# A change to a kernel

A Trainium2 kernel in Tile. Each change is traced through the code before it is run; then its result is given, and at the end why.

## The inputs

From the reference program:

~~~python
D_MODEL = 1024
BATCH = 1
SEQ = 512
DEPTH = 1
CTX_LEN = 256
GRID_W = 64
NORM_EPS = 1e-6
RW_HEAD = 64
RW_HEADS = D_MODEL // RW_HEAD
RW_DIM = RW_HEADS * RW_HEAD
RW_DECAY_LORA = 64
RW_AAA_LORA = 64
RW_GATE_LORA = 128
RW_GN_EPS = 64e-5
RW_COLS = 3 * RW_DIM + 2 * RW_DECAY_LORA + 2 * RW_AAA_LORA + RW_GATE_LORA
RW_SPLITS = (RW_DIM, 2 * RW_DIM, 3 * RW_DIM, 3 * RW_DIM + 2 * RW_DECAY_LORA, 3 * RW_DIM + 2 * RW_DECAY_LORA + 2 * RW_AAA_LORA)
SSM_DIM = 2 * D_MODEL
SSM_HEAD = 64
SSM_HEADS = SSM_DIM // SSM_HEAD
SSM_GROUPS = 4
SSM_HPG = SSM_HEADS // SSM_GROUPS
SSM_STATE = 128
SSM_CONV = 5
SSM_CHUNK = 128
SSM_BC = SSM_GROUPS * SSM_STATE
SSM_CONV_DIM = SSM_DIM + 2 * SSM_BC
SSM_COLS = SSM_DIM + SSM_CONV_DIM + 2 * SSM_HEADS
GATE_COLS = 2 * D_MODEL
N_IN = RW_COLS + SSM_COLS + GATE_COLS
IN_SPLITS = (RW_COLS, RW_COLS + SSM_COLS)
N_EXPERTS = 16
EXPERT_FF = 1024
EC_CAPACITY = 2
F32 = jnp.float32
kernel_name = 'hybrid_rwkv7_mamba2_ec_moe_dit_block'
~~~

## The kernel

This version passes the check below. Parts that the changes do not touch are left out, as marked.

~~~python
import itertools
import math
from contextlib import ExitStack
import concourse.bass as bass
import concourse.tile as tile
from concourse import mybir
F32 = mybir.dt.float32
F32R = mybir.dt.float32r
BF = mybir.dt.bfloat16
I32 = mybir.dt.int32
AF = mybir.ActivationFunctionType
OP = mybir.AluOpType
AX = mybir.AxisListType
PSUM = bass.MemoryType.PSUM
DRAM = bass.MemoryType.DRAM
D = 1024
SEQ = 512
CTX = 256
TOK = CTX + SEQ
KT = D // 128
NCOL = 64
ROWS = SEQ // NCOL
# ... lines 23 to 43 left out
ST = (0, 0, 2, 2, 2, 2, 2, 2, 1, 1, 0, 0, 0, 0, 0, 0)
# ... lines 45 to 72 left out
def rows128(ap):
# ... lines 74 to 76 left out
    return bass.AP(tensor=ap.tensor, offset=ap.offset, ap=[[128, n // 128], [1, 128]])
class Block:
    def __init__(self, tc, A, out):
        self.tc, self.nc, self.A, self.out = tc, tc.nc, A, out
    def consts(self, ctx):
        tc, nc, A = self.tc, self.nc, self.A
# ... lines 83 to 96 left out
    def params(self, stage, ps, tag, g):
# ... lines 98 to 100 left out
        for name, ap in g:
            rows = rows128(ap)
            n = rows.shape[0]
            nc.sync.dma_start(stage[r:r + n, :], rows)
# ... lines 105 to 108 left out
        pt = ps.tile([128, 512], F32, name="pt", tag=tag, bufs=4)
# ... lines 110 to 114 left out
    def rsqrt(self, pool, dst, src, scale, eps):
# ... lines 116 to 119 left out
        nc.vector.tensor_scalar(v, src, scale, eps, op0=OP.mult, op1=OP.add)
# ... lines 121 to 125 left out
        nc.vector.tensor_scalar(w, w, -0.5, 1.5, op0=OP.mult, op1=OP.add)
        nc.vector.tensor_mul(dst, y, w)
    def ada_rows(self, pool, psum, condT, g, m, tag, bufs):
        nc, A = self.nc, self.A
# ... lines 130 to 148 left out
        rows = pool.tile([128, 512], F32, name="adarow", tag="adarow", bufs=1)
        nc.scalar.activation(rows, ps, AF.Copy)
        return rows
    def mod_T(self, psum, rows, tag, bufs):
        nc = self.nc
        pt = psum.tile([128, 4, 4, 32], F32, name="modT", tag=tag, bufs=bufs)
        for b in range(4):
            nc.tensor.transpose(pt[:, b].rearrange("p q r -> p (q r)"), rows[:, b * 128:(b + 1) * 128], self.ident)
        return pt
    def phase0(self, hl, hc):
        tc, nc, A, c = self.tc, self.nc, self.A, self.c
        self.hlH = hl.tile([128, KT, SEQ], F32R, name="hlH")
        self.hlL = hl.tile([128, KT, SEQ], F32R, name="hlL")
        self.hcH = hc.tile([128, KT, CTX], F32R, name="hcH")
        self.hcL = hc.tile([128, KT, CTX], F32R, name="hcL")
        self.P = P = {}
        with tc.tile_pool(name="p0", bufs=1) as p, tc.tile_pool(name="p0p", bufs=1, space=PSUM) as ps:
# ... lines 166 to 188 left out
            nc.vector.tensor_scalar(self.muc[:, 0, :], self.muc[:, 0, :], -1.0, 1.0, op0=OP.mult, op1=OP.add)
# ... lines 190 to 210 left out
            rows = self.finish(ada)
            self.first = [self.load_w(3072, 128)]
            mt = self.mod_T(ps, rows, "ada", 1)
# ... lines 214 to 216 left out
            for r in range(2):
# ... lines 218 to 222 left out
                nc.vector.scalar_tensor_tensor(self.modAB[:, r, 0], self.modAB[:, r, 0], 1.0, P["npre1"],
                                               op0=OP.add, op1=OP.mult)
            for kt in range(KT):
                for r, t0, nt, H, L in both:
                    m = [self.modAB[:, r, i, kt:kt + 1] for i in range(2)]
                    x = xT[:, kt, cut[r]]
                    nc.vector.tensor_scalar(H[:, kt, :], x, *m, op0=OP.mult, op1=OP.add)
                    nc.scalar.activation(x, x, AF.Identity, bias=m[1], scale=m[0])
# ... lines 231 to 233 left out
    def late_params(self, pool, ps):
        A = self.A
        stage = pool.tile([128, 776], F32, name="stage", tag="t1", bufs=2)[:, :128]
        self.finish(self.params(stage, ps, "ra", [
            ("npre2", A["norm2_pre"]), ("w0", A["rw_w0"]), ("a0", A["rw_a0"]), ("kk", A["rw_kk"]), ("ka", A["rw_ka"]),
            ("rk", A["rw_rk"]), ("lnw", A["rw_ln_w"]), ("lnb", A["rw_ln_b"]), ("cb", A["ssm_conv_b"]), ("snorm", A["ssm_norm"])]))
# ... lines 240 to 263 left out
    def inproj_g(self, n, ctx, w):
# ... lines 265 to 267 left out
        pc = self.ip.tile([128, CTX], F32, name="pc", tag="ip", bufs=self.ipb) if ctx else None
        for j, (w_, H) in enumerate(((hi, 0), (hi, 1), (lo, 0))):
            x = (self.hlL, self.hcL) if H else (self.hlH, self.hcH)
            for kt in range(KT):
# ... lines 272 to 274 left out
                if ctx:
                    nc.tensor.matmul(pc[:n], w_[:, kt, :n], x[1][:, kt, :], **e)
                    yield CTX
        return pl, pc
    def shift(self, dst, off, pl, pc, blk):
# ... lines 280 to 282 left out
        if pc is not None:
            parts.append((dst[:, 0:CTX], pc, CTX))
        for o, ps, n in parts:
            nc.scalar.activation(o, ps, AF.Copy, scale=c0)
            nc.vector.scalar_tensor_tensor(o[:, 1:], ps[:, :n - 1], m0, o[:, 1:], op0=OP.mult, op1=OP.add)
            nc.vector.scalar_tensor_tensor(o[:, :n - 1], ps[:, 1:], m1, o[:, :n - 1], op0=OP.mult, op1=OP.add)
# ... lines 289 to 292 left out
    def masks(self):
        nc, c = self.nc, self.c
        with self.tc.tile_pool(name="mk", bufs=1) as m:
# ... lines 296 to 302 left out
            nc.vector.tensor_scalar(df[64:128], df[64:128], 64.0, None, op0=OP.add)
            nc.vector.tensor_copy(sf, si[:, 0:64])
            nc.vector.tensor_scalar(sf[64:128], sf[64:128], -64.0, None, op0=OP.add)
# ... lines 306 to 316 left out
    def setup1(self, pool, tp):
        nc, A, c, P = self.nc, self.A, self.c, self.P
# ... lines 319 to 323 left out
        nc.vector.tensor_scalar(self.ka1, P["ka"], -1.0, 1.0, op0=OP.mult, op1=OP.add)
# ... lines 325 to 352 left out
    def lora_in(self, pool):
# ... lines 354 to 357 left out
        self.shift(xw, CTX, pl, pc, 24)
# ... lines 359 to 362 left out
        self.shift(xa, CTX, pl, pc, 25)
# ... lines 364 to 380 left out
    def dt_in(self, pool):
# ... lines 382 to 384 left out
        nc.scalar.activation(t[:, 0:CTX], pc[:64], AF.Copy)
        nc.scalar.activation(t[:, CTX:].rearrange("p (c r) -> p r c", r=ROWS),
                             pl[:64].rearrange("p (r c) -> p r c", r=ROWS), AF.Copy)
        nc.sync.dma_start(self.dtd, t)
    def conv(self, pool, b, w):
# ... lines 390 to 394 left out
        if ctx:
            nc.scalar.activation(u[:, 2:2 + CTX], pc, AF.Copy)
        nc.scalar.activation(u[:, 262:774].rearrange("p (c r) -> p r c", r=ROWS),
                             pl.rearrange("p (r c) -> p r c", r=ROWS), AF.Copy)
# ... lines 399 to 401 left out
        nc.scalar.activation(acc[:, s:s + n], u[:, s:s + n], AF.Identity, bias=P["cb"][:, b:b + 1], scale=cw[:, b, 0:1])
        for k in range(1, 5):
            e = nc.gpsimd if k in CONVP else nc.vector
            for s0, n0 in cuts:
                e.scalar_tensor_tensor(acc[:, s0:s0 + n0], u[:, s0 + k:s0 + k + n0], cw[:, b, k:k + 1], acc[:, s0:s0 + n0],
                                       op0=OP.mult, op1=OP.add)
        nc.scalar.activation(sg[:, s:s + n], acc[:, s:s + n], AF.Sigmoid)
        nc.vector.tensor_mul(acc[:, s:s + n], acc[:, s:s + n], sg[:, s:s + n])
        if ctx:
            nc.gpsimd.dma_start(self.xd[b][:, 0:CTX], acc[:, 0:CTX])
        nc.gpsimd.dma_start(self.xd[b][:, CTX:], acc[:, 260:772])
    def zgate(self, pool, b, w, tag="zg", bufs=1):
# ... lines 414 to 417 left out
        if z:
            nc.scalar.activation(t, pl, AF.Tanh, scale=0.5)
            nc.vector.scalar_tensor_tensor(t, t, 1.0, pl, op0=OP.add, op1=OP.mult)
            nc.gpsimd.dma_start(self.zd[b], t)
# ... lines 422 to 458 left out
    def rw_in(self, pool, z):
# ... lines 460 to 466 left out
        for j, (x, p) in enumerate(blocks):
# ... lines 468 to 470 left out
            else:
# ... lines 472 to 475 left out
                self.shift(t[-1], CTX if x else 0, pl, pc, x + p)
# ... lines 477 to 518 left out
    def two(self, ps):
        return ps.tile([128, SEQ], F32, name="ra", tag="ra"), ps.tile([128, CTX], F32, name="rac", tag="ra")
    def rw_head(self, pool, ps, p, f):
# ... lines 522 to 551 left out
        nc.tensor.matmul(pl, self.bones, sq[:, CTX:], start=True, stop=True)
        nc.tensor.matmul(pc, self.bones, sq[:, :CTX], start=True, stop=True)
        nc.vector.tensor_scalar(rn[:, CTX:], pl, 1e-12, None, op0=OP.max)
        nc.vector.tensor_scalar(rn[:, :CTX], pc, 1e-12, None, op0=OP.max)
        nc.scalar.activation(rn, rn, AF.Ln)
        nc.scalar.activation(rn, rn, AF.Exp, scale=-0.5)
# ... lines 558 to 560 left out
    def rw_elem(self, pool, ps, p, d, f):
# ... lines 562 to 567 left out
        def low(i, bias):
# ... lines 569 to 571 left out
            for q, c in ((pl, slice(CTX, TOK)), (pc, slice(0, CTX))):
# ... lines 573 to 575 left out
            nc.scalar.activation(o[:, CTX:], pl, AF.Tanh, bias=bias, scale=0.5)
            nc.scalar.activation(o[:, :CTX], pc, AF.Tanh, bias=bias, scale=0.5)
            if HE[i]:
                nc.scalar.activation(o, o, AF.Identity, bias=self.half, scale=0.5)
            else:
                nc.vector.tensor_scalar(o, o, 0.5, 0.5, op0=OP.mult, op1=OP.add)
# ... lines 582 to 584 left out
        if d == 0:
            nc.vector.tensor_tensor_scan(s, self.smask, s, 0.0, OP.mult, OP.add)
        else:
            nc.vector.tensor_tensor_scan(s[:, ::-1], self.smask, s[:, ::-1], 0.0, OP.mult, OP.add)
# ... lines 589 to 592 left out
        nc.scalar.activation(E[:, :, now], ch(s), AF.Exp, scale=-C0)
        IE = tile(TOK, "IE")
        nc.scalar.activation(IE, s, AF.Exp, scale=C0)
# ... lines 596 to 611 left out
        nc.scalar.activation(a, a, AF.Identity, scale=P["ka"][:, p:p + 1], bias=self.ka1[:, p:p + 1])
# ... lines 613 to 615 left out
        if d == 0:
            nc.scalar.activation(ksum, ke[:, CTX:], AF.Copy)
        else:
            nc.vector.tensor_add(ksum, ksum, ke[:, CTX:])
        return AR, BK
    def rw_bonus(self, pool, ps, p):
# ... lines 622 to 627 left out
        nc.vector.tensor_mul(ksum, v[:, CTX:], pb)
        nc.gpsimd.dma_start(self.bond[p], ksum)
    def rw_products(self, pool, ps, p, d, AR, BK, f, t2, last=False):
# ... lines 631 to 639 left out
        Xs = [pool.tile([128, 20, 64], F32, name="X", tag="X", bufs=2) for _ in range(2)]
        for u0, m in ((0, 1), (4, 2), (8, 2)):
# ... lines 642 to 650 left out
            for a, X in enumerate(Xs):
                o = X[:, 4:20].rearrange("p (x u) t -> p u x t", x=2)[:, u0 - 4:u0] if m > 1 else X[:, 0:4, None]
                nc.vector.tensor_mul(o, pa[a], self.mk[:, d, None, 0:m].to_broadcast([128, 4, m, 64]))
            f()
            f()
        for a, X in enumerate(Xs):
            xs = X.rearrange("q (g u) t -> q g (u t)", u=2)
            for b in range(2):
                q = 2 * d + b
                nc.sync.dma_start(self.d1[p % 3][:, 24 * q + 12 * a:24 * q + 12 * a + 12, :],
                                  X[32 * q:32 * q + 32, 0:12, 32 * b:32 * b + 32])
            nc.sync.dma_start(self.d3[p % 3][d, :, 12 * a:12 * a + 12], X[64 * d:64 * d + 32, 0:12, 32:64])
# ... lines 663 to 677 left out
    def tri(self, pool, p):
# ... lines 679 to 686 left out
        for s in range(14, -1, -1):
            n, r = 15 - s, slice(s + 1, 16)
            prv = prod(2 * n * n).rearrange("p (h c t) -> p h c t", h=2, t=n)
            nc.vector.tensor_mul(prv, T[:, :, r, r], Ad[:, 0:2, s, r][:, :, None, :].to_broadcast([96, 2, n, n]))
            nc.vector.reduce_sum(T[:, :, r, s], prv, axis=AX.X)
# ... lines 692 to 698 left out
        for c in range(0, 16, 2):
            n = c + 2
            prv = prod(32 * n).rearrange("p (c s t) -> p c s t", c=2, s=16)
            nc.vector.tensor_mul(prv, T[:, 1, c:c + 2, 0:n][:, :, None, :].to_broadcast([96, 2, 16, n]),
                                 Ad[:, 2, :, 0:n][:, None].to_broadcast([96, 2, 16, n]))
            nc.vector.reduce_sum(W[:, c:c + 2], prv, axis=AX.X)
            if c % 4:
                yield
        for s in range(0, 16, 2):
            n = 16 - s
            prv = prod(32 * n).rearrange("p (c s x) -> p c s x", c=16, s=2)
            nc.vector.tensor_mul(prv, W[:, :, s:16][:, :, None, :].to_broadcast([96, 16, 2, n]),
                                 U[:, s:s + 2, s:16][:, None].to_broadcast([96, 16, 2, n]))
            nc.vector.reduce_sum(Tf[:, 16:32, s:s + 2], prv, axis=AX.X)
# ... lines 713 to 717 left out
    def tri2(self, pool, ps, tag, p):
# ... lines 719 to 745 left out
        for u0 in (0, 12):
            px = ps.tile([128, 12, 32], F32, name="py", tag=tag)
# ... lines 748 to 791 left out
    def scan(self, pool, ps, p, side):
# ... lines 793 to 801 left out
        for s in range(12):
# ... lines 803 to 809 left out
            if s == 3:
                for h in range(2):
                    y.append(ps.tile([128, 2, 256], F32, name=f"py{h}", tag="y", bufs=2))
# ... lines 813 to 821 left out
                nc.scalar.activation(R, pr, AF.Copy)
            else:
                nc.vector.tensor_copy(R, pr)
            if p == 0:
                next(side, None)
            if s < 11:
                pn = ctile()
                for d in range(2):
                    mm(pn[H[d]], self.ident[H[d], H[d]], SV[H[d], :, d, j], True, False)
            if s >= 4:
                for r, a, d in every:
                    mm(part(r, a, d), SV[H[d], r, d, j, a], RT[H[d], r, a, j], False, False)
            self.feed(self.hop)
            pq = ctile()
            for r, a, d in every:
                mm(pq[H[d], r, a], TT[H[d], r, a, j], R[H[d], r, a])
            nc.vector.tensor_copy(SV[H[0], :, 0, j], pq[H[0]])
            nc.scalar.activation(SV[H[1], :, 1, j], pq[H[1]], AF.Copy)
            if p == 0:
                next(side, None)
            self.feed(self.hop)
            if s < 11:
                for r, a, d in every:
                    mm(pn[H[d], r, a], BT[:, r, d, j, a], SV[:, r, d, j, a], False, True)
                for d in range(2):
                    o = SV[H[d], :, d, j + 1] if j < 1 else nxt[0][H[d], :, d, 0]
                    nc.vector.tensor_mul(o, pn[H[d]], self.PC[H[d], 2 * p:2 * p + 2, :, s:s + 1].to_broadcast([64, 2, 2, 64]))
            if s >= 4:
                for r, a, d in every:
                    mm(part(r, a, d), SV[:, r, d, j, a], RB[:, r, d, a, j], False, True)
            for _ in range(SS if p == 0 else 1):
                next(side, None)
            self.feed(self.hop)
        return y
    def rw_out(self, pool, ps, pp, py):
        nc, P = self.nc, self.P
        tile = lambda tag, bufs=1: pool.tile([128, SEQ], F32, name=tag, tag=tag, bufs=bufs)
        psum = lambda: ps.tile([128, SEQ], F32, name="po", tag="A", bufs=1)
        half = lambda t: t.rearrange("p (h t) -> p h t", h=2)
        ys = pool.tile([128, 2, 2, 256], F32, name="oy", tag="oy", bufs=1)
        for h in range(2):
            nc.scalar.activation(ys[:, h], py[h], AF.Copy)
        yield
        for r in range(2):
            p, y = 2 * pp + r, ys[:, :, r]
            bon = tile("obon")
            nc.sync.dma_start(bon, self.bond[p])
            lg = pool.tile([128, 128], F32, name="lg", tag="lg", bufs=1)
            nc.sync.dma_start(lg, self.A["rw_g2"][0][:, p * 128:(p + 1) * 128])
            yield
            pm = psum()
            nc.tensor.matmul(half(pm), self.bones, y, start=True, stop=True)
            dv = tile("od")
            nc.vector.scalar_tensor_tensor(half(dv), half(pm), -1.0 / 64, y, op0=OP.mult, op1=OP.add)
            nc.scalar.activation(y, half(dv), AF.Square)
            yield
            pv = psum()
            nc.tensor.matmul(half(pv), self.bones, y, start=True, stop=True)
            sd = tile("osd")
            nc.scalar.activation(sd, pv, AF.Ln, bias=self.gneps, scale=1.0 / 64)
            nc.scalar.activation(sd, sd, AF.Exp, scale=-0.5)
            nc.vector.tensor_mul(dv, dv, sd)
            nc.scalar.activation(dv, dv, AF.Identity, bias=P["lnb"][:, p:p + 1], scale=P["lnw"][:, p:p + 1])
            nc.vector.tensor_add(dv, dv, bon)
            yield
            pg = psum()
            nc.tensor.matmul(pg, lg, self.xg, start=True, stop=True)
            nc.vector.tensor_mul(dv, dv, pg)
            hl = pool.tile([128, 2, SEQ], F32R, name="ohl", tag="ohl", bufs=1)
            nc.scalar.activation(hl[:, 0], dv, AF.Copy)
            nc.vector.tensor_sub(hl[:, 1], dv, hl[:, 0].bitcast(F32))
            nc.gpsimd.dma_start(self.yad[p], hl.bitcast(F32))
    def ssd_setup(self, sp, p, ps):
        nc, A = self.nc, self.A
        self.sp = sp
        sel = self.sel = sp.tile([128, 64], F32R, name="sel")
        nc.vector.tensor_add(sel, self.ident[:, 0:64], self.ident[:, 64:128])
        self.fore = sp.tile([128, 4, 128], I32, name="fore")
        self.ncumT = sp.tile([128, 4, 64], F32, name="ncumT")
        jp = self.columns(self.ncumT.rearrange("p c h -> p (c h)"))
# ... lines 902 to 912 stand in the diff
        self.sfT = sp.tile([128, 6, 64], F32, name="sfT")
        self.dec = sp.tile([128, 4, 64], F32, name="dec")
        T = lambda n: p.tile([64, TOK], F32, name=n)
        x, u, w, s2, q = (T(f"dt{i}") for i in range(5))
        nc.sync.dma_start(x, self.dtd)
        prm = p.tile([64, 2], F32, name="dtprm")
        nc.sync.dma_start(prm[:, 0:1], A["ssm_dt_bias"][0].rearrange("d h -> (d h)")[:, None])
        nc.sync.dma_start(prm[:, 1:2], A["ssm_a_log"][0].rearrange("d h -> (d h)")[:, None])
        na = p.tile([64, 1], F32, name="dtna")
        nc.scalar.activation(na, prm[:, 1:2], AF.Exp)
        nc.vector.tensor_scalar(na, na, -1.0, None, op0=OP.mult)
        nc.vector.tensor_scalar(x, x, prm[:, 0:1], None, op0=OP.add)
        nc.scalar.activation(u, x, AF.Abs)
        nc.scalar.activation(u, u, AF.Exp, scale=-1.0)
        nc.vector.tensor_scalar(w, u, 2.0, None, op0=OP.add)
        nc.vector.reciprocal(w, w)
        nc.vector.tensor_mul(u, u, w)
        nc.vector.tensor_mul(s2, u, u)
        nc.vector.tensor_scalar(q, s2, 2.0 / 17, 2.0 / 15, op0=OP.mult, op1=OP.add)
        for k in (13, 11, 9, 7, 5, 3, 1):
            nc.vector.tensor_mul(q, q, s2)
            nc.vector.tensor_scalar(q, q, 2.0 / k, None, op0=OP.add)
        nc.vector.tensor_mul(q, q, u)
        dt = q
        nc.vector.scalar_tensor_tensor(dt, x, 0.0, q, op0=OP.max, op1=OP.add)
        da = u
        nc.vector.tensor_scalar(da, dt, na, None, op0=OP.mult)
        m128 = w
        nc.gpsimd.memset(m128, 1.0)
        nc.vector.memset(m128[:, CTX:].rearrange("p (c t) -> p c t", t=128)[:, :, 0:1], 0.0)
        cum, opp = x, s2
        hf, hb = slice(0, 32), slice(32, 64)
        L, C = slice(CTX, TOK), slice(0, CTX)
        def scan(o, h, t, back):
            r = slice(None, None, -1) if back else slice(None)
            nc.vector.tensor_tensor_scan(o[h, t][:, r], m128[h, t], da[h, t][:, r], 0.0, OP.mult, OP.add)
        scan(cum, hf, L, False)
        scan(cum, hb, L, True)
        scan(opp, hf, L, True)
        scan(opp, hb, L, False)
        scan(opp, hf, C, True)
        scan(opp, hb, C, False)
        nc.vector.tensor_sub(opp, opp, da)
        nc.scalar.activation(opp, opp, AF.Exp)
        nc.vector.tensor_mul(opp, opp, dt)
        nc.vector.tensor_copy(self.CH[0:64], cum[:, L])
        nc.vector.tensor_sub(self.CH[64:128], cum[:, L], self.CH[0:64].bitcast(F32))
        end = p.tile([64, 4], F32, name="dtend")
        cc = cum[:, L].rearrange("p (c t) -> p c t", t=128)
        nc.vector.tensor_copy(end[hf], cc[hf, :, 127])
        nc.vector.tensor_copy(end[hb], cc[hb, :, 0])
        yield
        tile = lambda n: ps.tile([128, n, 64], F32, name="dtp", tag="A", bufs=1)
        pt = tile(4)
        for c in range(4):
            nc.tensor.transpose(pt[:, c], cum[:, CTX + 128 * c:CTX + 128 * c + 128], self.ident[0:64, 0:64])
        nc.scalar.activation(self.ecumT, pt, AF.Exp)
        nc.vector.tensor_scalar(self.ncumT, pt, -1.0, None, op0=OP.mult)
        yield
        pt = tile(4)
        for c in range(4):
            nc.tensor.transpose(pt[:, c], dt[:, CTX + 128 * c:CTX + 128 * c + 128], self.ident[0:64, 0:64])
        nc.vector.tensor_copy(self.dtT, pt)
        ln = self.sfT[:, 0:4]
        nc.vector.tensor_scalar(ln, self.dtT, 1e-37, None, op0=OP.max)
        nc.scalar.activation(ln, ln, AF.Ln)
        nc.vector.tensor_add(self.ncumT, self.ncumT, ln)
        yield
        pt = tile(6)
        for c in range(6):
            nc.tensor.transpose(pt[:, c], opp[:, 128 * c:128 * c + 128], self.ident[0:64, 0:64])
        nc.vector.tensor_copy(self.sfT, pt)
        yield
        pt = tile(4)
        for c in range(4):
            nc.tensor.matmul(pt[:, c], end[:, c:c + 1].to_broadcast([64, 128]), self.ident[0:64, 0:64], start=True, stop=True)
        nc.scalar.activation(self.dec, pt, AF.Exp)
    hd = staticmethod(lambda t: t.rearrange("p (e v) -> p e v", v=64))
    def per_head(self, t, i, d, g):
        return t[:, i, d * 32 + 8 * g:d * 32 + 8 * g + 8][:, :, None].to_broadcast([128, 8, 64])
    def ssd_prep(self, pool, ps, g):
        nc, hd = self.nc, self.hd
        any_ps = lambda: ps.tile([128, 512], F32, name="sps", tag="sps", bufs=2)
        Bc = pool.tile([128, TOK], F32, name="Bc", tag="Bc", bufs=1)
        nc.sync.dma_start(Bc, self.xd[16 + g])
        Cc = pool.tile([128, SEQ], F32, name="Cc", tag="Cc", bufs=1)
        nc.sync.dma_start(Cc, self.xd[20 + g][:, CTX:])
        xc = pool.tile([128, 4, TOK], F32, name="xc", tag="xc", bufs=1)
        for b in range(4):
            nc.sync.dma_start(xc[:, b], self.xd[4 * g + b])
        xt = pool.tile([128, 6, 512], F32, name="xt", tag="xt", bufs=2)
        Bt = pool.tile([128, 6, 128], F32, name="Bt", tag="Bt", bufs=1)
        cb = pool.tile([128, 512], F32, name="cb", tag="cb", bufs=2)
        yi = pool.tile([128, 4, 512], F32, name="yi", tag="yi", bufs=2)
        self.sg[g] = xt, cb, yi
        cd = pool.tile([128, 4, 9], F32, name="cd", tag="cd", bufs=1)
        yield 0
        for i0, n in ((0, 4), (4, 2)):
            pt = any_ps()
            for i in range(n):
                nc.tensor.transpose(pt[:, i * 128:i * 128 + 128], Bc[:, (i0 + i) * 128:(i0 + i) * 128 + 128], self.ident)
            nc.scalar.activation(Bt[:, i0:i0 + n].rearrange("p i n -> p (i n)"), pt[:, :n * 128], AF.Copy)
            yield 512 * n
        for i in range(6):
            pt = any_ps()
            for b in range(4):
                nc.tensor.transpose(pt[:, b * 128:b * 128 + 128], xc[:, b, i * 128:i * 128 + 128], self.ident)
            nc.scalar.activation(xt[:, i], pt, AF.Copy)
            yield 2048
        pt = any_ps()
        for c in range(4):
            nc.tensor.matmul(pt[:, c * 128:c * 128 + 128], Bc[:, CTX + c * 128:CTX + c * 128 + 128], Cc[:, c * 128:c * 128 + 128],
                             start=True, stop=True)
        nc.scalar.activation(cb, pt, AF.Copy)
        t = pool.tile([128, 512], F32, name="xs", tag="xs", bufs=3).rearrange("p (c t) -> p c t", c=4)
# ... lines 1028 to 1033 stand in the diff
            hs = pool.tile([128, 4, 512], F32, name="hs", tag="hs", bufs=1)
            xss = []
            scaled = lambda i: self.ssd_scaled(pool, xt, i, d, g)
            xss = [scaled(0), scaled(1)]
            pt = any_ps()
            for i in range(2):
                nc.tensor.matmul(pt, Bt[:, i], xss[i], start=i == 0, stop=i == 1)
                xss.append(scaled(2 + cs[i]))
                yield 2048
            nc.scalar.activation(hs[:, cs[0]], pt, AF.Copy)
            for k in range(3):
                c, cn = cs[k], cs[k + 1]
                pt = any_ps()
                nc.tensor.matmul(pt, Bt[:, 2 + c], xss[2 + k], start=True, stop=True)
                if k == 0:
                    xss.append(scaled(2 + cs[2]))
                nc.vector.tensor_mul(hd(hs[:, cn]), hd(hs[:, c]), self.per_head(self.dec, c, d, g))
                nc.vector.tensor_add(hs[:, cn], hs[:, cn], pt)
                yield 2048
            for k in range(4):
                c = cs[k]
                pt = any_ps()
                nc.tensor.matmul(pt, Cc[:, c * 128:c * 128 + 128], hs[:, c], start=True, stop=True)
                if d == 0:
                    nc.vector.tensor_mul(hd(yi[:, c]), hd(pt), self.per_head(self.ecumT, c, d, g))
                else:
                    t = pool.tile([128, 512], F32, name="xs", tag="xs", bufs=3)
                    nc.vector.tensor_mul(hd(t), hd(pt), self.per_head(self.ecumT, c, d, g))
                    nc.vector.tensor_add(yi[:, c], yi[:, c], t)
                    t = pool.tile([128, 512], F32, name="xs", tag="xs", bufs=3)
                    nc.vector.tensor_mul(hd(t), hd(xt[:, 2 + c]), cd[:, c, 0:8, None].to_broadcast([128, 8, 64]))
                    nc.vector.tensor_add(yi[:, c], yi[:, c], t)
                yield 2048
    def ssd_scaled(self, pool, xt, i, d, g):
        xs = pool.tile([128, 512], F32, name="xs", tag="xs", bufs=3)
        self.nc.vector.tensor_mul(self.hd(xs), self.hd(xt[:, i]), self.per_head(self.sfT, i, d, g))
        return xs
    def ssd_main(self, pool, ps, g, prep):
        nc, P = self.nc, self.P
        xt, cb, yi = self.sg[g]
        units = [(b, i) for b in range(4) for i in range(2)]
# ... lines 1075 to 1097 stand in the diff
                             skip_group_check=True)
            for c in range(4):
                nc.tensor.matmul(py[:, c], yi[:, c, b * 128:b * 128 + 128], self.ident, start=False, stop=False,
                                 skip_group_check=True)
            for c in range(4):
                for i in range(2):
# ... lines 1104 to 1110 stand in the diff
                front(*units[n + 1])
            self.weave(prep, self.prepc)
            self.feed(self.hop)
            if i:
                back(b)
        if prep is not None:
            self.weave(prep, 1 << 30)
    def weave(self, gen, cols):
        while gen is not None and cols > 0:
            n = next(gen, None)
            if n is None:
# ... lines 1122 to 1134 stand in the diff
            sq = pool.tile([128, SEQ], F32, name="y2s", tag="y2s", bufs=1)
            nc.scalar.activation(sq, y, AF.Square)
            nc.vector.tensor_add(self.sqs, self.sqs, sq)
        hl = pool.tile([128, 2, SEQ], F32R, name="yhl", tag="yhl", bufs=1)
        w = P["snorm"][:, B:B + 1]
        nc.scalar.activation(hl[:, 0], y, AF.Copy, scale=w)
        nc.vector.scalar_tensor_tensor(hl[:, 1], y, w, hl[:, 0].bitcast(F32), op0=OP.mult, op1=OP.subtract)
        nc.sync.dma_start(self.ybd[B], hl.bitcast(F32))
    def ssd_norm(self, pool, ps):
        nc = self.nc
        self.rsb = self.sqs
        tile = lambda: ps.tile([128, 512], F32, name="pss", tag="sps", bufs=2)
        pss = tile()
        for i in range(4):
            nc.tensor.matmul(pss[:, i:i + 1], self.sqs[:, i * 128:i * 128 + 128], self.ones[:, 0:1], start=True, stop=True)
        rs = pool.tile([128, 4], F32, name="nrs")
        self.rsqrt(pool, rs, pss[:, 0:4], 1.0 / 2048, 4 * EPS)
        yield
        pss = tile()
        for i in range(4):
            nc.tensor.matmul(pss[:, i * 128:i * 128 + 128], rs[:, i:i + 1].to_broadcast([128, 128]), self.ident, start=True, stop=True)
        nc.vector.tensor_copy(self.rsb, pss)
    def load_ya(self, pool):
        ya = []
        for tag, n, bufs in (("xc", 3, 1), ("hs", 2, 1), ("xt", 3, 2)):
            t = pool.tile([128, n, 2, SEQ], F32R, name="ya_" + tag, tag=tag, bufs=bufs)
            p = len(ya)
            for i in range(n):
                self.nc.gpsimd.dma_start(t[:, i], self.yad[p + i])
            ya += [t[:, i] for i in range(n)]
        self.ya = ya
    def project_a(self, ob, g, w):
        nc = self.nc
        nc.scalar.activation(g, g, AF.Sigmoid)
        po = self.ip.tile([128, SEQ], F32, name="pl", tag="ip", bufs=self.ipb)
        for j, (x, h) in enumerate(((0, 0), (0, 1), (1, 0))):
            for k in range(8):
                nc.tensor.matmul(po, w[x][:, k], self.ya[k][:, h], start=k + j == 0, stop=k == 7 and j == 2)
                yield SEQ
        nc.vector.tensor_mul(g, g, po)
        nc.sync.dma_start(self.tad[ob], g)
    def merge(self, hl, pool, ps):
        nc, A = self.nc, self.A
        yb = {}
        def load_y(k):
            yb[k] = pool.tile([128, 2, SEQ], F32R, name="yb", tag="yb", bufs=5)
            nc.gpsimd.dma_start(yb[k], self.ybd[k])
        ta, g = {}, {}
        def load_g(ob):
            ta[ob] = pool.tile([128, SEQ], F32, name="ta", tag="ta", bufs=4)
            nc.sync.dma_start(ta[ob], self.tad[ob])
            g[ob] = pool.tile([128, SEQ], F32, name="gt", tag="gt", bufs=4)
            nc.sync.dma_start(g[ob], self.gd[8 + ob])
            nc.scalar.activation(g[ob], g[ob], AF.Sigmoid)
            nc.vector.tensor_mul(g[ob], g[ob], self.rsb)
        W = A["proj_b"][0].rearrange("(k p) n -> p k n", p=128)
        w = {}
        def load_k(k):
            own = [pool.tile([128, 1, 1024], F32R, name="wk" + n, tag="wk" + n, bufs=16 - KH) for n in "hl"] if k >= KH else (None, None)
            raw = pool.tile([128, 1, 1024], F32, name="kraw", tag="kraw", bufs=2) if k else None
            w[k] = [t[:, 0] for t in self.split_w(W[:, k:k + 1], 1024, *own, m=1, raw=raw)]
        wo = [hl.tile([128, KT, 512], F32R, name=f"wo{i}", tag=t) for i, t in enumerate(("hlH", "hlL"))]
        self.wo = [wo, self.wq]
        Wo = A["w_out"][0].rearrange("(k p) n -> p k n", p=128)
        def load_o(j):
            h, k = divmod(j, 4)
            ks = slice(2 * k, 2 * k + 2)
            raw = pool.tile([128, 2, 512], F32, name="oraw", tag="oraw", bufs=ORB)
            self.split_w(Wo[:, ks, 512 * h:512 * h + 512], 512, *(x[:, ks] for x in self.wo[h]), m=2, raw=raw)
        po = [None] * 8
        def mm(obs, k):
            if k == 0:
                for ob in obs:
                    po[ob] = ps.tile([128, 512], F32, name="mp", tag="mp", bufs=8)
            for lo in range(2):
                for ob in obs:
                    for h in range(2 - lo):
                        nc.tensor.matmul(po[ob], w[k][lo][:, ob * 128:ob * 128 + 128], yb[k][:, h], start=k + h + lo == 0,
                                         stop=k == 15 and lo == 1)
        def out(ob):
# ... lines 1215 to 1242 left out
    def merge_out(self, hl, pool, ps):
        nc, A = self.nc, self.A
# ... lines 1245 to 1266 left out
        def rsqrt2(dst, ss):
            v, y = tile(1, "rv", 2), tile(1, "ry", 2)
            nc.vector.tensor_scalar(ss[:, 0:1], ss[:, 0:1], ss[:, 1:2], 1.0 / D, op0=OP.add, op1=OP.mult)
            nc.scalar.activation(y, ss[:, 0:1], AF.Sqrt, bias=self.eps)
            nc.vector.tensor_scalar(v, ss[:, 0:1], EPS, None, op0=OP.add)
# ... lines 1272 to 1276 left out
        def residual(i):
# ... lines 1278 to 1283 left out
            for h in range(2):
                x = self.x1[:, i, H[h]]
                nc.vector.scalar_tensor_tensor(x, pg[i][h], s1, x, op0=OP.mult, op1=OP.add)
# ... lines 1287 to 1307 left out
        def scores(i):
            nc.vector.scalar_tensor_tensor(aff[:, i], lg[i], rs2[:, i:i + 1], br, op0=OP.mult, op1=OP.add)
# ... lines 1310 to 1336 left out
        for k in range(KT):
            nc.tensor.matmul(pl[:, 4], self.mod2[:, 1, k:k + 1].to_broadcast([128, 128]), rt[:, 1, k], start=k == 0, stop=k == KT - 1)
# ... lines 1339 to 1353 left out
        nc.scalar.activation(m[:, 4:5], self.eps, AF.Exp)
        b = lambda t: t[:, :, None].to_broadcast([128, 4, 16])
        nc.vector.reduce_max(m[:, 0:4], aff, axis=AX.X)
        nc.vector.tensor_sub(aff, aff, b(m[:, 0:4]))
        nc.scalar.activation(aff, aff, AF.Exp)
        nc.vector.reduce_sum(m[:, 4:8], aff, axis=AX.X)
# ... lines 1360 to 1374 left out
    def ada_late(self, pool, gi):
        nc, A, c, P = self.nc, self.A, self.c, self.P
# ... lines 1377 to 1381 left out
        rows = yield from self.ada_rows(pool, self.ip, self.condT, gi + 1, 32, "ip", self.ipb)
        mt = self.mod_T(self.ip, rows, "ip", self.ipb)
# ... lines 1384 to 1386 left out
        for q in range(2):
# ... lines 1388 to 1392 left out
            nc.vector.tensor_add(e[0][pr, :512], e[0][pr, :512], rows[pr])
            nc.vector.tensor_mul(e[0][pr, :512], e[0][pr, :512], e[1][pr, :512])
            nc.sync.dma_start(self.Gd[gi:gi + 1, cs], e[0][pr, :512])
        if gi == 1:
            nc.vector.scalar_tensor_tensor(self.mod2[:, 0], self.mod2[:, 0], 1.0, P["npre2"], op0=OP.add, op1=OP.mult)
# ... lines 1398 to 1421 left out
    def route_in(self, rp, pool):
        nc, A = self.nc, self.A
# ... lines 1424 to 1429 left out
        nc.vector.scalar_tensor_tensor(self.rt[:, 0], self.rt[:, 1], -.5, self.mod2[:, 0, :, None].to_broadcast([128, KT, 16]),
                                       op0=OP.mult, op1=OP.mult)
        self.G1 = pool.tile([128, D], F32, name="G1", tag="G1")
        nc.sync.dma_start(self.G1, self.Gd[0:1, :].to_broadcast([128, D]))
# ... lines 1434 to 1451 left out
        pt = ps.tile([128, 4, 16], F32, name="pps", tag="plg", bufs=1)
        for i in range(4):
            nc.tensor.transpose(pt[:, i], w[8][:, i * 128:i * 128 + 128], self.ident[0:16, 0:16])
        nc.vector.tensor_scalar(sel, pt, 0.0, None, op0=OP.is_lt)
# ... lines 1456 to 1470 left out
    def one_hot(self, o, e):
        n = list(o.shape)
        self.nc.vector.tensor_tensor(o, e[..., None].to_broadcast(n), self.slot[:, None, None, :].to_broadcast(n), op=OP.is_equal)
    def gather(self, ps, tags, h):
# ... lines 1475 to 1483 left out
        for kt in range(KT):
# ... lines 1485 to 1489 left out
            nc.scalar.activation(self.xe[h][:, kt].rearrange("p e s -> p (e s)"), pt, AF.Identity,
                                 bias=self.mod2[:, 1, kt:kt + 1], scale=self.mod2[:, 0, kt:kt + 1])
            yield
    def experts(self, slots, hl, rp, pool, ps):
# ... lines 1494 to 1531 left out
        def front_last(fill, steps):
# ... lines 1533 to 1535 left out
            for f in range(2):
                for q in range(2):
                    if f and not q:
                        self.finish(sums())
                        rows([0])
                    w1, w3 = take(180 + 4 * f + 2 * q), take(181 + 4 * f + 2 * q)
                    for j in range(4):
# ... lines 1543 to 1548 left out
                        if f and kt == FH:
                            hidden(e, 0)
                            rows([1, 2])
# ... lines 1552 to 1555 left out
            py = back(e)
            next(py)
            hidden(e, 1)
            rows([3])
            self.tc.keep_in_program_order(nc.scalar.activation(fin2[:, 1, 135:136], self.eps, AF.Sqrt))
            next(py)
            gates(e)
            return self.finish(py)
        def twice(e):
            if e not in OH:
                o2 = OH[e] = self.op.tile([128, 4, 2, 64], F32R, name="o2", tag="o2", bufs=1)
                self.one_hot(o2, self.posT[:, :, e:e + 1].to_broadcast([128, 4, 2]))
# ... lines 1568 to 1584 left out
        def gates(e):
# ... lines 1586 to 1589 left out
            nc.vector.reduce_sum(self.gate[:, e:e + 1], pg, axis=AX.X)
            if 3 < e < 15:
                by_slot(e, o2)
        def back(e):
            py = ps.tile([128, 512], F32, name="pye", tag="py", bufs=2)
            for k in range(4):
                w2 = take(12 * e + 8 + k)
                for j in range(2):
                    kt = 2 * k + j
                    for c in range(2):
                        nc.tensor.matmul(py[64 * c:64 * c + 64], hd[e][:, kt], w2[j][:, 512 * c:512 * c + 512],
                                         start=kt == 0, stop=kt == 7, skip_group_check=True)
                yield
            if e == 15:
                return py
            yf[e] = yfs.rearrange("p a (b f) -> p (a b) f", b=2)[:, e % 4]
            nc.scalar.activation(yf[e], py, AF.Copy, scale=self.gate[:, e:e + 1])
# ... lines 1607 to 1626 left out
        def tokens(dst, src, o2):
            pt = ps.tile([128, 512], F32, name="tok", tag="py", bufs=2)
# ... lines 1629 to 1640 left out
        def inv_rms(dst, src):
            n = src.shape[1]
            y, v, w = (fin2[:, 1, 140 + 4 * j:140 + 4 * j + n] for j in range(3))
            nc.scalar.activation(y, src, AF.Sqrt, scale=1.0 / D, bias=self.eps)
            nc.vector.tensor_scalar(v, src, 1.0 / D, EPS, op0=OP.mult, op1=OP.add)
# ... lines 1646 to 1660 left out
        def rows(r):
            for i in r:
                for c in range(2):
                    cs = slice(512 * c, 512 * c + 512)
                    a = self.acc[:, i, cs]
                    nc.vector.scalar_tensor_tensor(a, a, fin2[:, 1, 172 + i:173 + i], G[:, cs], op0=OP.mult, op1=OP.mult)
                    (nc.gpsimd if c or i < 3 else nc.vector).tensor_add(a, a, self.x1[:, i, cs])
                nc.sync.dma_start(self.out[0, i * 128:i * 128 + 128, :], self.acc[:, i])
# ... lines 1669 to 1671 left out
        for e in range(16):
# ... lines 1673 to 1683 left out
            elif e == 13:
# ... lines 1685 to 1688 left out
                nc.gpsimd.dma_start(G, self.Gd[1:2, :].to_broadcast([128, D]))
                Gh, pairs, row, half = fin[:, 0], fin2[:, 1, 0:128], fin2[:, 1, 128:132], fin2[:, 1, 132:133]
                for h in range(2):
                    nc.gpsimd.dma_start(Gh[64 * h:64 * h + 64], self.Gd[1:2, 512 * h:512 * h + 512].to_broadcast([64, 512]))
# ... lines 1693 to 1701 left out
            elif e == 15:
# ... lines 1703 to 1706 left out
                with self.tc.manual_schedule(engines=set(ML)):
                    py = front_last(fill, ST)
# ... lines 1709 to 1728 left out
        nc.vector.scalar_tensor_tensor(y, py, self.gate[:, 15:16], a, op0=OP.mult, op1=OP.add)
# ... lines 1730 to 1734 left out
        nc.vector.scalar_tensor_tensor(y, y, rs, x, op0=OP.mult, op1=OP.add)
        nc.gpsimd.indirect_dma_start(out=self.out.rearrange("b s (h d) -> (b s h) d", h=2),
                                     out_offset=bass.IndirectOffsetOnAxis(ap=idx[:, :1], axis=0), in_=y, in_offset=None)
def body(tc, A, out):
    with ExitStack() as ctx:
        B = Block(tc, A, out)
        B.consts(ctx)
        B.lo, B.pin, B.low, B.late = tc.nc.vector, False, {}, iter(())
# ... lines 1743 to 1746 left out
        B.xd, B.zd, B.gd = dts("xd", 24, [128, TOK]), dts("zd", 16, [128, SEQ]), dts("gd", 16, [128, SEQ])
        B.dtd = dt("dtd", [64, TOK])
        B.bond = [dt(f"bond{p}", [128, SEQ]) for p in range(8)]
        B.ALd = [dt(f"ALd{p}", [6, 2, 128, 2, 2, 128]) for p in range(4)]
        B.RTd = [dt(f"RTd{p}", [4, 2, 128, 2, 128]) for p in range(4)]
        B.RBd = [dt(f"RBd{p}", [4, 2, 128, 2, 2, 128]) for p in range(4)]
        B.BTd = [dt(f"BTd{p}", [6, 2, 128, 2, 2, 128]) for p in range(4)]
        B.TTd = [dt(f"TTd{p}", [6, 2, 128, 2, 128]) for p in range(4)]
        B.VTd = [dt(f"VTd{p}", [2, 128, 12, 128]) for p in range(4)]
        B.tad = dts("tad", 8, [128, SEQ])
        B.yad = dts("yad", 8, [128, 2, SEQ])
        B.ybd = dts("ybd", 16, [128, 2, SEQ])
        B.d1 = [dt(f"d1{i}", [32, 96, 32]) for i in range(3)]
        B.d2 = [dt(f"d2{i}", [96, 2, 32, 32]) for i in range(2)]
        B.d3 = [dt(f"d3{i}", [2, 32, 24, 32]) for i in range(3)]
        B.Gd = dt("Gd", [2, D])
        pl = lambda n, **k: tc.tile_pool(name=n, bufs=1, reuse_waits="tile", **k)
# ... lines 1764 to 1766 left out
        B.wp = wpx.enter_context(pl("wp"))
        with ExitStack() as hx:
# ... lines 1769 to 1790 left out
            with pl("ip", space=PSUM) as B.ip, pl("sc") as sc, pl("scp", space=PSUM) as scp, ExitStack() as scx:
# ... lines 1792 to 1796 left out
                with tc.manual_schedule(engines={mybir.EngineType.PE}):
                    for p in range(4):
                        py = B.scan(sc, scp, p, side)
                        if p == 0:
# ... lines 1801 to 1805 left out
                            sp = hx.enter_context(pl("ssdc", side="right"))
                            sc2 = scx.enter_context(pl("sc2"))
                            B.late = itertools.chain(B.ada_late(sc2, 0), B.ada_late(sc2, 1))
                        side = B.rw_out(sc2, scp, p, py)
                        next(side)
                        if p == 1:
                            setup = B.ssd_setup(sp, sc2, scp)
# ... lines 1813 to 1826 left out
            B.zeros(sp)
# ... lines 1828 to 1875 left out
_INS = ["x", "c", "ctx", "c_ctx", "ada_w", "ada_b", "norm1_pre", "norm1_post", "norm2_pre", "norm2_post", "w_in", "rw_mu",
        "rw_w0", "rw_w2", "rw_a0", "rw_a2", "rw_g2", "rw_kk", "rw_ka", "rw_rk", "rw_ln_w", "rw_ln_b", "ssm_conv_w",
        "ssm_conv_b", "ssm_dt_bias", "ssm_a_log", "ssm_d", "ssm_norm", "proj_a", "proj_b", "w_out", "router", "exp_w1",
# ... lines 1879 to 1884 left out
    arrays, A = {}, {}
# ... lines 1886 to 1888 left out
        A[name] = nc.dram_tensor(f"in_{name}_dram", a.shape, mybir.dt.from_np(a.dtype), kind="ExternalInput").ap()
# ... lines 1890 to 1894 left out
~~~

## The check

Each version is built for the chip and then run in the instruction-level simulator with its race detector on. The run must end, and the outputs must be finite and agree with the reference within bounds. A version can fail by a data race, a semaphore race, a deadlock, NaN or inf, wrong values, a read of memory that it has not written, or a refusal by the build. The simulator fills memory that was never written with NaN and refuses most reads of bytes that still belong to an earlier tile. Tile gives a tile its slot at its first write; tiles of one tag take their slots in the order in which the code first writes them, while other ready work may be reordered; a deadlock over slots is found when the kernel is built.

## Change 1, to the kernel above

~~~diff
--- before.py
+++ after.py
@@ -902,11 +902,8 @@
         for c in range(4):
             nc.vector.tensor_scalar(self.fore[:, c], jp, 0.0, None, op0=OP.is_ge)
         nc.vector.memset(self.ones, 1.0)
-        self.dpar = sp.tile([128, 16], F32, name="dpar")
-        dall = p.tile([128, 32], F32, name="dall")
-        nc.sync.dma_start(dall, bass.AP(tensor=A["ssm_d"].tensor, offset=A["ssm_d"].offset, ap=[[0, 128], [1, 32]]))
-        for h in range(2):
-            nc.vector.tensor_copy(self.dpar[64 * h:64 * h + 64, :], dall[64 * h:64 * h + 64, h::2])
+        self.skip = sp.tile([128, 32], F32, name="skip")
+        nc.sync.dma_start(self.skip, bass.AP(tensor=A["ssm_d"].tensor, offset=A["ssm_d"].offset, ap=[[0, 128], [1, 32]]))
         self.CH = sp.tile([128, SEQ], F32R, name="CH")
         self.ecumT = sp.tile([128, 4, 64], F32, name="ecumT")
         self.dtT = sp.tile([128, 4, 64], F32, name="dtT")
@@ -1028,6 +1025,7 @@
         nc.vector.tensor_mul(t, pt.rearrange("p (c t) -> p c t", c=4), self.ident[:, None].to_broadcast([128, 4, 128]))
         nc.vector.reduce_sum(cd[:, :, 8], t, axis=AX.X)
         nc.vector.tensor_mul(cd[:, :, 0:8], cd[:, :, 8:9].to_broadcast([128, 4, 8]), self.dtT[:, :, 32 + 8 * g:40 + 8 * g])
+        nc.vector.tensor_add(cd[:, :, 0:8], cd[:, :, 0:8], self.skip[:, None, 8 * g:8 * g + 8].to_broadcast([128, 4, 8]))
         yield 2048
         for d in range(2):
             cs = [0, 1, 2, 3] if d == 0 else [3, 2, 1, 0]
@@ -1075,23 +1073,18 @@
         ms, tl = {}, {}
         def front(b, i):
             if i == 0:
-                z = tl[b] = [pool.tile([128, SEQ], F32, name=n, tag=n, bufs=2) for n in ("zt", "xk")]
-                nc.sync.dma_start(z[0], self.zd[4 * g + b])
-                nc.sync.dma_start(z[1], self.xd[4 * g + b][:, CTX:])
+                tl[b] = pool.tile([128, SEQ], F32, name="zt", tag="zt", bufs=2)
+                nc.sync.dma_start(tl[b], self.zd[4 * g + b])
             pt = [ps.tile([128, 4, 128], F32, name=n, tag=n, bufs=k) for n, k in (("sel", 2), ("selb", 1))]
             X = pool.tile([128, 4, 128], F32, name="X", tag="X", bufs=2)
             for d in range(2):
                 r = d * 32 + 8 * g + 2 * b + i
                 nc.tensor.matmul(pt[d].rearrange("p c t -> p (c t)"), self.sel[:, r:r + 1].to_broadcast([128, 128]), self.CH, start=True, stop=True)
-                if d:
-                    for c in range(4):
-                        nc.scalar.activation(X[:, c], pt[d][:, c], AF.Identity, bias=self.ncumT[:, c, r:r + 1])
-                else:
-                    nc.vector.tensor_add(pt[d], pt[d], self.ncumT[:, :, r:r + 1].to_broadcast([128, 4, 128]))
+                for c in range(4):
+                    nc.scalar.activation((pt[0], X)[d][:, c], pt[d][:, c], AF.Exp, bias=self.ncumT[:, c, r:r + 1])
             nc.vector.copy_predicated(X, self.fore, pt[0])
-            nc.scalar.activation(pt[0], X, AF.Exp)
             M = ms[b, i] = pool.tile([128, 4, 128], F32, name="M", tag="M", bufs=4)
-            nc.vector.tensor_mul(M, pt[0], cb.rearrange("p (c t) -> p c t", c=4))
+            nc.vector.tensor_mul(M, X, cb.rearrange("p (c t) -> p c t", c=4))
         def back(b):
             py = ps.tile([128, 4, 128], F32, name="sy", tag="sy", bufs=1)
             nc.tensor.matmul(py.rearrange("p c t -> p (c t)"), self.zb[:, :128], self.zb, start=True, stop=True,
@@ -1104,7 +1097,7 @@
                     h = 128 * b + 64 * i
                     nc.tensor.matmul(py[64 * i:64 * i + 64, c], xt[:, 2 + c, h:h + 64], ms[b, i][:, c], start=False,
                                      stop=False, skip_group_check=True)
-            self.ssd_out(pool, 4 * g + b, py, *tl[b])
+            self.ssd_out(pool, 4 * g + b, py, tl[b])
         front(*units[0])
         for n, (b, i) in enumerate(units):
             if n + 1 < len(units):
@@ -1122,13 +1115,12 @@
                 return
             cols -= n
             self.feed(n * self.mix)
-    def ssd_out(self, pool, B, py, z, xk):
+    def ssd_out(self, pool, B, py, z):
         nc, P = self.nc, self.P
         y = pool.tile([128, SEQ], F32, name="y2", tag="y2", bufs=2)
         v = lambda t: t.rearrange("p (c r) -> p c r", r=ROWS)
-        nc.vector.scalar_tensor_tensor(y.rearrange("p (r c) -> p c r", r=ROWS), v(xk), self.dpar[:, B:B + 1],
-                                       v(py.rearrange("p c t -> p (c t)")), op0=OP.mult, op1=OP.add)
-        nc.vector.tensor_mul(y, y, z)
+        rows = lambda t: t.rearrange("p (r c) -> p c r", r=ROWS)
+        nc.vector.tensor_mul(rows(y), v(py.rearrange("p c t -> p (c t)")), rows(z))
         if B == 0:
             nc.scalar.activation(self.sqs, y, AF.Square)
         else:
~~~

### Trace

1. The diff, hunk by hunk.
 - Setup: `dpar` [128,16], the temporary `dall` and two half copies go. `self.skip` [128,32] F32 in `sp` is filled by one broadcast DMA of `ssm_d`.
 - Prep: one VectorE add puts a slice of `skip` into `cd[:, :, 0:8]`.
 - Front: the `xk` tile and its DMA go, and `tl[b]` becomes a single `zt` tile. Both directions are now exponentiated on ScalarE with a bias (`pt[0]` in place, `pt[1]` into `X`), the select follows, and `M` reads `X`.
 - Back and `ssd_out`: the `xk` argument goes. One multiply of `py` by `z` replaces the scalar-tensor op and the multiply.

2. Does `skip` hold the right head at the right index? The DMA source is `ap=[[0, 128], [1, 32]]`, so every partition holds all 32 heads. The old code had partition half h of column B equal to head 2B+h. With B=4g+b that is head 8g+2b+h. The new slice `8 * g:8 * g + 8` covers heads 8g to 8g+7: 0..7 for g=0, 16..23 for g=2 and 24..31 for g=3. The free axis of `xt` is 512 = 4 blocks of 128 channels, or 8 heads of 64. Block b, half i falls at head 2b+i, which agrees with `h = 128 * b + 64 * i`. The indices agree.

3. Is D·x added once, and to the right tokens? The only printed consumer of `cd[:, c, 0:8]` is `nc.vector.tensor_mul(hd(t), hd(xt[:, 2 + c]), cd[:, c, 0:8, None]...)`, in the `else` branch, so d=1 only. It runs for k=0..3 with c=3,2,1,0, once per chunk. `xt[:, 2 + c]` is the transpose of `xd` at columns 256+128c, which is the same data as the old `self.xd[4 * g + b][:, CTX:]`. The partition is the token and the value is x, so t = x·(diag·dt + D).
 It is added to `yi[:, c]`, and `back` transposes that into `py` through `self.ident`. For b=3 it takes columns 384..511, which are heads 6 and 7. The skip term therefore arrives before the gate, as before.

4. Could the addition spoil another use of `cd`? Column 8 holds the diagonal sum and is read before the add. The add touches only columns 0..7. The in-place operand has the same shape and pattern [128,4,8] as the output, so each element replaces itself. `skip[:, None, ...]` broadcasts to [128,4,8]. Both inputs are SBUF F32 starting at partition 0, so the quadrant warning of the VectorE page of the Trainium skill does not apply.
 The multiply before it is on the same engine, and the skill says the pipeline drain does not make that read safe by itself. Tile tracks the write of `cd` and generates the wait. This closes.

5. Who writes `skip` before its first read? The DMA stands before the first `yield` of `ssd_setup`. `dtT`, read one line above the new add, is written in a later piece of the same generator. Any driver that has produced `dtT` has already issued the DMA, and the tile dependency waits for its completion. The first read is legal. The tile also comes from `sp`, as `ecumT` and `dtT` do, so it lives as long as they do.

6. Space: `skip` costs 128 bytes per partition against 64 for `dpar`. `dall` frees 128 bytes and two `xk` slots free 4096. Growth is negligible, and the PSUM tags `sel` (2), `selb` (1) and `sy` (1) are unchanged. No printed line still reads `dpar` or `xk`. The parts left out cannot be checked.

7. Front, traced for b=0, i=0, g=0. At d=0, r=0; the matmul with start and stop fills `pt[0]` with cum over the 512 tokens. Four activations, c=0..3, write `pt[0][:, c] = exp(pt[0][:, c] + ncumT[:, c, 0])` in place. Each is 128 F32 columns; the whole tile is 2048 bytes, one bank. ScalarE may write 4-byte elements to PSUM. At d=1, r=32; four activations write `X[:, c]` from `pt[1]`. The last unit, g=3, b=3, i=1, has r=31 and r=63, both within 64.
 `copy_predicated(X, self.fore, pt[0])` reads one PSUM tensor and an SBUF mask as before, and the multiply takes `X` and `cb` from SBUF in the same quadrant.

8. Is there a bank conflict or a slot cycle? `pt[0]` is written by TensorE, then ScalarE, then read by VectorE. Each depends on the previous through the tile, so Tile orders them in the bank. The old last reader of `pt[0]` was the `M` multiply and the new one is the select, so the slot comes free earlier. `X` has two slots: written by ScalarE, overwritten by the select, read by `M`. The next `X` needs only the `M` of two units back, and no `M` waits on a later `X`. `M` keeps four slots for two per b, and `zt` two with its release in `ssd_out`. No cycle forms.

9. Does exponentiating before selecting give the same values? The selected entries have arguments cum_t − cum_s + ln dt in both versions; select and exp commute on them. The direction of the mask is unchanged.
 The unselected ones do differ. In the forward direction with t < s the argument is a positive sum of up to 127 terms |da|, and in the backward direction the mirror case. If such a sum passes about 88, Exp gives +inf. Does that inf go anywhere? In `X`, an inf at a position with `fore` true is overwritten by the finite forward value. In `pt[0]`, an inf at `fore` false is not copied. The copy is a predicated move, not a multiplication by a mask, so 0·inf never occurs. `M` reads only `X` after the select, so an inf reaches neither `M` nor `py`.
 The old order kept every exponential bounded. The new one leaves a possible inf in dead elements, which matters only if the check rejects an intermediate inf. The sizes of `ssm_a_log` and `ssm_dt_bias` are not printed, so whether 88 is reached cannot be settled.

10. Clamped entries: dt is held at 1e-37, so ln is at least about −85.2, and the diagonal argument is then ln dt. Exp underflows to small values at worst and yields no NaN.

11. `ssd_out` layout: `y` and `z` are row-major over (r c), `py` column-major over (c r). Previously `y` was written through "(r c) -> c r" and then multiplied by `z` elementwise. Now `rows(y)` and `rows(z)` use the same view against `v(py)`. For c=1, r=2, y and z are at 2·64+1=129 and py at 1·8+2=10, as before. There is one PSUM input. `B == 0` still starts `sqs`, with `y` complete before it.

12. Weighing: layout, head index, single addition, dependencies and slots all close. The riskiest new access is the unmasked `AF.Exp` on `(pt[0], X)[d][:, c]`. It is closed for the outputs by `nc.vector.copy_predicated(X, self.fore, pt[0])`, which discards the wrong triangle before `M`. The remaining risk is an objection to inf in a discarded intermediate, which is possible but not shown. The forecast is a pass, with NaN or inf as the alternative.

Verdict before the run: it passes the check (chance of passing: 66 in 100).

### Result

The version produced NaN or inf.

~~~text
NonfiniteError: dt.float32@sel_11809_set:[[512, 128], [1, 128]]_acted has 2 nonfinite elements, 0.01220703125%
~~~

## Trying a fix

Step 9 found this fault. `sel` is the tag of `pt[0]`, so the forward `AF.Exp` overflowed; `[[512, 128], [1, 128]]` is one chunk, and 2 of its 16384 elements are 0.0122 percent. The repair is to apply Exp only to arguments that `self.fore` has selected.

~~~diff
--- before.py
+++ after.py
@@ -1082,6 +1082,7 @@
                 nc.tensor.matmul(pt[d].rearrange("p c t -> p (c t)"), self.sel[:, r:r + 1].to_broadcast([128, 128]), self.CH, start=True, stop=True)
                 for c in range(4):
-                    nc.scalar.activation((pt[0], X)[d][:, c], pt[d][:, c], AF.Exp, bias=self.ncumT[:, c, r:r + 1])
+                    nc.scalar.activation((pt[0], X)[d][:, c], pt[d][:, c], AF.Identity, bias=self.ncumT[:, c, r:r + 1])
             nc.vector.copy_predicated(X, self.fore, pt[0])
+            nc.scalar.activation(X, X, AF.Exp)
             M = ms[b, i] = pool.tile([128, 4, 128], F32, name="M", tag="M", bufs=4)
             nc.vector.tensor_mul(M, X, cb.rearrange("p (c t) -> p c t", c=4))
~~~

Both biases stay on ScalarE, as finite sums. After the select, `X` holds only differences of at most zero plus ln dt, the arguments that the passing kernel exponentiated, so Exp stays bounded. `M` still reads `X`, and the skip term stays in `cd`. No tile or slot is added. The in-place Exp adds one dependency each way between ScalarE and VectorE, without a cycle. The remaining risk is a fault in the skip or output hunks that the early stop hid. Chance of passing: 93 in 100.

The patched version passed the check.

The run confirms that no nonfinite value remains and that the skip and gate hunks pass in this combination; no run tested those hunks alone, and the patched version was not run on a chip. The patch cures the fault, since Exp no longer receives the discarded arguments. It gives up the part of the change that fused Exp with the bias, at the cost of one more activation per unit.

## Why change 1 failed

The deciding rule comes from the check, which fails on NaN or inf, here in an intermediate that the select would have discarded. Before the change, `nc.vector.copy_predicated(X, self.fore, pt[0])` stood ahead of `nc.scalar.activation(pt[0], X, AF.Exp)`, so every exponentiated argument was at most ln dt. By the printed code a chip would likely not be harmed: the inf is discarded before `M` reads `X`.

The trace in hindsight. Step 9 reached the exact place and wrote that the new order leaves "a possible inf in dead elements, which matters only if the check rejects an intermediate inf". Step 12 then called the objection "possible but not shown". The check lists "NaN or inf" as a failure of its own, beside its demand that the outputs be finite, so an inf that is later discarded could still count.

Step 9 also left ln dt_s out of its unselected argument: the decay sum must exceed about 88.7 minus ln dt_s, a higher bar when dt is below 1. It stopped at the unprinted input sizes. The printed code did show that the removed lines bounded every argument of Exp and that the new ones do not, at every head and chunk. That asymmetry should have outweighed the output-only argument.

Step 12 says the risk is "closed for the outputs", which is sound, but the forecast needed it closed for every written tile. The patched version closes it there.

To carry over. When a change moves an Exp ahead of the select that discards the wrong triangle, bound its argument over every element it writes, because this check rejects an inf in an intermediate even if no output uses it.
